# A change to a kernel

A Trainium2 kernel in raw Bass. Each change is traced through the code before it is run; then its result is given, and at the end why.

## The inputs

From the reference program:

~~~python
D_MODEL = 1024
BATCH = 1
SEQ = 256
DEPTH = 1
PLE_DIM = 256
D_POOL = 512
POOL_WINDOWS = (2, 4, 8, 16)
N_POOL_GROUPS = len(POOL_WINDOWS)
POOL_GROUP = D_POOL // N_POOL_GROUPS
D_ATTN = D_MODEL - D_POOL
N_HEADS = 8
HEAD_DIM = D_ATTN // N_HEADS
MOBA_BLOCK = 256
MOBA_TOPK = 3
Q_CHUNK = 32
NUM_BUCKETS = 32
MAX_DISTANCE = 128
D_FF = 2816
CONV_WIDTH = 3
EPS = 1e-6
D_IN = D_POOL + 3 * D_ATTN
DEPTH_2 = 2
CONV_WIDTH_2 = 512
CONV_K = 3
SWA_HEADS = 8
SWA_KV_HEADS = 2
SWA_HEAD_DIM = 64
WINDOW = 128
SWA_BLOCK = 128
GLA_HEADS = 4
GLA_DK = 64
GLA_DV = 128
GLA_GATE_RANK = 16
GLA_GATE_TAU = 16.0
GLA_CHUNK = 64
MLA_HEADS = 4
MLA_Q_RANK = 256
MLA_KV_RANK = 128
MLA_NOPE = 64
MLA_ROPE = 32
MLA_V = 128
MLA_BLOCK = 128
ROPE_THETA = 10000.0
D_FF_2 = ((-(-8 * D_MODEL // 3) + 255) // 256) * 256
ALPHA = (2.0 * DEPTH_2) ** 0.25
BETA = (8.0 * DEPTH_2) ** -0.25
LN_EPS = 1e-5
RMS_EPS = 1e-6
N_EVEN = (DEPTH_2 + 1) // 2
N_ODD = DEPTH_2 // 2
EVEN_IN = sum(EVEN_SPLITS)
def setup_inputs(seed=0):
    out = dict(first_inputs(seed))
    for name, value in second_inputs(seed + 1).items():
        if name != "x":
            out[name + "_2"] = value
    return out
def setup_inputs(seed=0):
    import zlib
    import numpy as np
    out = dict(_drawn_inputs(seed))
    spreads = {}
    factors = {'conv_b': 3.52,
     'ev_sinks_2': 8.0,
     'od_gla_w_gate_2': 3.902,
     'od_gla_b_gate_2': 8.0,
     'od_gla_norm_g_2': 8.0,
     'od_mla_q_norm_g_2': 8.0,
     'od_mla_kv_norm_g_2': 8.0}
    for name, (base, spread) in spreads.items():
        noise = np.random.default_rng([zlib.crc32(name.encode()), seed]).standard_normal(out[name].shape)
        drawn = base * np.exp(spread * noise) if base else spread * noise
        out[name] = __import__('jax').numpy.asarray(drawn.astype(out[name].dtype))
    for name, factor in factors.items():
        out[name] = (out[name] * factor).astype(out[name].dtype)
    return out
~~~

## The kernel

This version passes the check below. Parts that the changes do not touch are left out, as marked.

~~~python
from contextlib import ExitStack
import math
import numpy as np
import concourse.bass as bass
from concourse import mybir
F32 = mybir.dt.float32
F32R = mybir.dt.float32r
U8 = mybir.dt.uint8
ALU = mybir.AluOpType
ACT = mybir.ActivationFunctionType
AX_X = mybir.AxisListType.X
P = 128
SEQ = 256
D = 1024
NCH = D // P
PLE = 256
HEADS, DH = 8, 64
D_FF = 2816
NFF = D_FF // P
ALPHA = 4.0 ** 0.25
RMS_EPS, LN_EPS = 1e-6, 1e-5
BUCKETS, MAX_DISTANCE = 32, 128
GLA_H, GLA_CHUNK, GLA_TAU = 4, 64, 16.0
MLA_H, MLA_QK = 4, 96
NEG = -1e30
UNIT = 1024
SLOTS = 6
# ... lines 28 to 46 left out
N_VEC = _at
LEVELS = (0, 1, 2, 4, 8, 16, 32, 64)
class Cursor:
    def __init__(self):
        self.n, self.turn, self.per = 0, None, 0
    def at(self, more=0):
        n = self.n + more
        return n if self.turn is None else self.turn * self.per + n
    def enter(self, turn, per):
        self.turn, self.per, self.start = turn, per, self.n
    def leave(self, turns):
        assert self.n - self.start == self.per, (self.n, self.start, self.per)
        self.n, self.turn = self.start + self.per * turns, None
class Chain:
    def __init__(self, eng, sem):
        self.eng, self.sem, self.count = eng, sem, Cursor()
    def done(self, ins):
        self.count.n += 1
        return ins.then_inc(self.sem, 1)
    def settle(self):
        self.eng.wait_ge(self.sem, self.count.at())
def build(nc, d, out):
    with ExitStack() as ctx:
        def sb(name, shape, dt=F32):
            return ctx.enter_context(nc.sbuf_tensor(name, shape, dt))
        def sem(name):
            return ctx.enter_context(nc.semaphore(name))
        raw = sb("raw", [P, SLOTS, UNIT])
# ... lines 75 to 77 left out
        op_hi = sb("op_hi", [P, NCH, SEQ], F32R)
        op_lo = sb("op_lo", [P, NCH, SEQ], F32R)
        mix_hi = sb("mix_hi", [P, NCH, SEQ], F32R)
        mix_lo = sb("mix_lo", [P, NCH, SEQ], F32R)
        y = sb("y", [P, NCH, SEQ])
# ... lines 83 to 90 stand in the diff
        stat = sb("stat", [P, 2, 8])
        work = sb("work", [P, 17, SEQ])
        vec = sb("vec", [P, N_VEC])
# ... lines 94 to 100 stand in the diff
        invc = sb("invc", [P, 4, 16])
        masks = sb("masks", [P, 2, 384])
        rope = sb("rope", [P, SEQ])
        gmask = sb("gmask", [P, len(LEVELS), P], U8)
        scan0 = sb("scan0", [P, SEQ])
        pt = sb("pt", [P, 2, SEQ])
        ps = ctx.enter_context(nc.psum_tensor("ps", [P, 8, 512], F32))
        scratch = nc.dram_tensor("bias_rows", (HEADS, 384), F32, kind="Internal")
        gmask_f = proj[:, 12:16, :].rearrange("p a b -> p (a b)").rearrange("p (l k) -> p l k", l=len(LEVELS))
        skew = y
        strip = work[0:BUCKETS + 1, 15:17, 0:192]
        table = work[0:HEADS, 13:15, 0:192]
        pads = work[:, 0:13, :].rearrange("p a b -> p (a b)")[:, 0:12 * (16 + SEQ)] \
            .rearrange("p (k c t) -> p k c t", k=3, c=4)
        u_pad, pad_b, pad_c = pads[:, 0], pads[:, 1], pads[:, 2]
# ... lines 116 to 123 left out
        wide = bias[:, :, :].rearrange("p a b -> p (a b)")
        mq = wide[:, 0:1024].rearrange("p (h t) -> p h t", h=4)
# ... lines 126 to 144 stand in the diff
            return ps[:, b, c * SEQ:c * SEQ + SEQ]
        def acc(c):
            return chunk(c // 2, c % 2)
        def pair(t, i):
            return t[:, 2 * i:2 * i + 2, :]
        def bank2(b):
            return ps[:, b, :].rearrange("p (c t) -> p c t", c=2)
        def vcol(name, c, n=1):
            at = VEC[name] + c
            return vec[:, at:at + n]
        def fp(ap):
            return ap.bitcast(F32)
        def over(ap, n):
            return ap.unsqueeze(1).to_broadcast([ap.shape[0], n, ap.shape[1]])
# ... lines 159 to 165 stand in the diff
                at = [sp.snap(r * SLOTS + s) for s in range(SLOTS)]
                for s in range(SLOTS):
                    sp.wait_ge(S["split_done"], r * SLOTS + (s - SLOTS + 1))
                    sp.dma_start(raw[:, s, :], d["stream"][bass.ds(at[s], 1)].rearrange("a p n -> p (a n)")
                                 ).then_inc(raw_loaded[s], 16)
# ... lines 171 to 199 stand in the diff
            def take():
                pe.wait_ge(S["split_done"], unit.at(1))
# ... lines 202 to 209 left out
            def out_chunk(o, operand=None):
                s = take()
                for k in range(NCH):
                    if operand is not None and k % 2 == 0:
                        pe.wait_ge(S["operand_ready"], 4 * operand + k // 2 + 1)
                    w = slice(k * P, k * P + P)
                    m = three(o, w_hi[:, s, w], w_lo[:, s, w], op_hi[:, k, :], op_lo[:, k, :], k == 0, k == NCH - 1)
                given(m)
            def in_chunk(xh, xl, first, last):
                s = take()
                for c in range(NCH):
                    w = slice(c * P, c * P + P)
                    m = three(acc(c), w_hi[:, s, w], w_lo[:, s, w], xh, xl, first and c % 2 == 0, last,
                              skip_group_check=True)
# ... lines 224 to 236 left out
            def mean_over_features(b, src, ready):
                for piece in range(4):
# ... lines 239 to 247 stand in the diff
                    out_chunk(chunk(5 + 2 * c, 0))
                def down(c, j, first=False, last=False):
                    pe.wait_ge(S["h_ready"], j)
# ... lines 251 to 269 left out
            def attention(n, q, k, v, o, fillers, mixed):
# ... lines 271 to 297 left out
                for t in range(n + 2):
# ... lines 299 to 302 left out
                    for c in fillers[t]:
                        pe.wait_ge(S["mix_ready"], mixed + c + 1)
                        in_chunk(mix_hi[:, c, :], mix_lo[:, c, :], c == order[0], c == order[-1])
# ... lines 306 to 332 stand in the diff
            pe.wait_ge(S["evac"], EV_IN + 14)
            attention(
                HEADS,
                q=lambda h: proj[h % 2 * 64:h % 2 * 64 + 64, 4 + h // 2, :],
                k=lambda h: proj[h % 2 * 64:h % 2 * 64 + 64, 8 + h // 2, :],
# ... lines 338 to 358 stand in the diff
                out_chunk(chunk(c % 4, 0), 3)
            token_unit(128, op_hi, op_lo, 0, 8, True)
            pe.wait_ge(S["evac"], EV_EVEN + 19)
            attention(
# ... lines 363 to 365 left out
                v=lambda h, t: vtok[:, t, h % 2 * 64:h % 2 * 64 + 64],
# ... lines 367 to 376 stand in the diff
                if i:
                    pe.wait_ge(S["level_kept"], i)
# ... lines 379 to 385 stand in the diff
                        for t in range(2):
                            if m:
                                at = a * SEQ + t * P
# ... lines 389 to 393 left out
            for c in range(12):
                if c >= 4:
                    pe.wait_ge(S["evac"], EV_ODD + c - 3)
                if c == 8:
                    pe.wait_ge(S["evac"], EV_ODD + 3)
                    for a in range(2):
# ... lines 400 to 409 stand in the diff
            level(1, LEVELS[1])
# ... lines 411 to 443 left out
            for h in range(GLA_H):
# ... lines 445 to 447 left out
                pe.matmul(bank(6 + a, r * SEQ + P, P), v1, att[:, r, (2 * a + 1) * P:(2 * a + 2) * P],
                          start=True, stop=False)
# ... lines 450 to 460 stand in the diff
                q=lambda h: mq[0:MLA_QK, h, :], k=lambda h: mk[0:MLA_QK, h, :],
                v=lambda h, t: mv[:, t, h * P:h * P + P],
# ... lines 463 to 477 stand in the diff
                if split.turn is not None or split.n >= SLOTS:
                    act.wait_ge(S["units_done"], split.at(1 - SLOTS))
                act.activation(w_hi[:, s, :], raw[:, s, :], ACT.Copy).then_inc(S["split_hi_done"], 1)
                split.n += 1
# ... lines 482 to 485 left out
            def unit_done():
# ... lines 487 to 503 stand in the diff
                r = g % 2
# ... lines 505 to 525 left out
            def feed_forward(convolve, late=0):
# ... lines 527 to 562 left out
                step(ahead=not late)
# ... lines 564 to 626 stand in the diff
                copy_out(proj[:, c, :] if c < 16 else swa_k, chunk(c % 4, 0))
            step()
            unit_done()
            for t in range(2):
# ... lines 631 to 642 stand in the diff
                    act.wait_ge(S["decayed"], i - 1)
                act.activation(ge, gd, ACT.Exp, scale=1.0 / GLA_TAU).then_inc(S["decay_exp"], 1)
            for c in range(12):
# ... lines 646 to 649 left out
                if c == 4:
                    act.wait_ge(S["evac"], EV_ODD + 4)
# ... lines 652 to 659 stand in the diff
                    own.done(act.activation(ge, ge, ACT.Exp, scale=-1.0))
# ... lines 661 to 688 left out
            decay(8)
# ... lines 690 to 712 stand in the diff
                dve.tensor_tensor(w_lo[:, s, :], raw[:, s, :], fp(w_hi[:, s, :]), ALU.subtract
                                  ).then_inc(S["split_done"], 1)
                split.n += 1
# ... lines 716 to 719 left out
            def unit_done():
                dve.wait_ge(S["units_done"], unit.at())
# ... lines 722 to 746 stand in the diff
                        m = dve.tensor_scalar(y[:, c, :], acc(c), vcol(gain, c), None, ALU.mult)
                    if b < 3:
                        own.done(m)
                m.then_inc(S["acc_free"], 1)
# ... lines 751 to 764 stand in the diff
                                             ).then_inc(S["z_ready"], 1)
# ... lines 766 to 786 stand in the diff
                dve.tensor_tensor(lo, src, fp(hi), ALU.subtract).then_inc(S["mix_ready"], n)
# ... lines 788 to 824 left out
            def feed_forward(convolve, late=0):
# ... lines 826 to 864 left out
                    own.count.leave(turns)
# ... lines 866 to 878 stand in the diff
                    chained(dve.tensor_tensor(pad_b[:, :, 1:n], u_pad[:, :, 1:n], u_pad[:, :, 0:n - 1], ALU.add))
# ... lines 880 to 895 left out
            for g in range(4):
                src = chunk(6 + g // 2, g % 2)
                chained(dve.tensor_scalar(mix_hi[:, g, :], src, vcol("pool_scale", g), None, ALU.mult))
                dve.scalar_tensor_tensor(mix_lo[:, g, :], src, vcol("pool_scale", g), fp(mix_hi[:, g, :]),
                                         ALU.mult, ALU.subtract).then_inc(S["mix_ready"], 1)
# ... lines 901 to 914 stand in the diff
                step()
                dve.wait_ge(S["sig_done"], c + 1)
                chained(dve.tensor_tensor(sq[:, c, :], sq[:, c, :], acc(c), ALU.mult))
# ... lines 918 to 924 stand in the diff
                    dve.wait_ge(S["evac"], EV_EVEN + 12)
# ... lines 926 to 943 left out
            attention(HEADS, lambda h: masks[:, 1, :], DH ** -0.5, [0, 1, 1, 1, 1, 1, 1, 0, 1, 1], 2,
# ... lines 945 to 955 stand in the diff
            def quarters(t):
# ... lines 957 to 977 left out
            def decayed(i, m):
# ... lines 979 to 984 left out
                _, qr = halves(proj[:, 4:6, :].rearrange("p a t -> p (a t)"), m)
# ... lines 986 to 997 left out
            for c in range(12):
                step()
                if c == 8:
                    dve.wait_ge(S["gate_z"], 1)
# ... lines 1002 to 1010 stand in the diff
                    dve.scalar_tensor_tensor(y[:, 2, :], proj[:, 3, :], vcol("kv_g", 0), rinv[:, SEQ:512],
                                             ALU.mult, ALU.mult).then_inc(S["mla_normed"], 1)
# ... lines 1013 to 1057 left out
            dve.tensor_copy(cross[:, 1, :], bank(7, 0, SEQ)).then_inc(S["cross_kept"], 1)
            dve.wait_ge(S["mla_evac"], 3)
# ... lines 1060 to 1069 stand in the diff
                put_mix(2 * a, 2, o)
# ... lines 1071 to 1080 stand in the diff
    t = w.reshape(k // P, P, n // P, P)
# ... lines 1082 to 1097 left out
    parts = [units_of(w[:, 0:1536], "out"), token_units(w[:, 1536:]), units_of(i["w_out"][0], "in"),
             feed_forward_units(i["w_up"][0][:, :D_FF], i["w_up"][0][:, D_FF:], i["w_down"][0]),
             units_of(i["w_ple"][0], "in"), units_of(i["w_ple_gate"][0], "out")]
# ... lines 1101 to 1124 left out
    parts = [columns(i[n][0]) for n in ("g_mix_pre", "g_mix_post", "g_ffn_pre", "g_ffn_post", "pool_scale")]
# ... lines 1126 to 1138 left out
    strip = np.zeros((BUCKETS + 1, 384), np.float32)
    strip[bucket, np.arange(384)] = dist >= 0
    strip[BUCKETS] = np.where(dist >= 0, 0.0, NEG)
# ... lines 1142 to 1145 left out
    invc = np.stack([1.0 / np.minimum(np.arange(16) + 1, 2 ** (g + 1)) for g in range(4)])
    s, t = tok[:, None], tok[None, :]
    gmask = [(s == t)] + [(s // (2 * m) == t // (2 * m)) & (s % (2 * m) < m) & (t % (2 * m) >= m) for m in LEVELS[1:]]
# ... lines 1149 to 1151 left out
    rope = np.zeros((P, SEQ))
# ... lines 1153 to 1155 left out
            "invc": np.tile(invc[None], (P, 1, 1)), "masks": np.stack([causal, window], 1), "rope": rope,
            "gmask": np.stack(gmask, 1),
            "scan0": np.tile(((np.arange(SEQ) % GLA_CHUNK) != 0)[None], (P, 1))}
# ... lines 1159 to 1182 left out
~~~

## The check

Each version is built for the chip and then run in the instruction-level simulator with its race detector on. The run must end, and the outputs must be finite and agree with the reference within bounds. A version can fail by a data race, a semaphore race, a deadlock, NaN or inf, wrong values, a read of memory that it has not written, or a refusal by the build. The simulator fills memory that was never written with NaN and refuses most reads of bytes that still belong to an earlier tile.

## Change 1, to the kernel above

~~~diff
--- before.py
+++ after.py
@@ -83,8 +83,10 @@
         sq = sb("sq", [P, NCH, SEQ])
         proj = sb("proj", [P, 16, SEQ])
         vtok = sb("vtok", [P, 2, 512])
-        root = sb("root", [P, 512])
         rinv = sb("rinv", [P, 512])
+        tok_var = sb("tok_var", [P, 8])
+        tok_rinv = sb("tok_rinv", [P, 8])
+        minus_half = sb("minus_half", [P, 8])
         bias = sb("bias", [P, HEADS, 384])
         logit = sb("logit", [P, 2, 384])
         probT = sb("probT", [P, 2, 384])
@@ -94,7 +96,6 @@
         ident = sb("ident", [P, P])
         flip = sb("flip", [P, P])
         mean_w = sb("mean_w", [P, 3, P])
-        eps = sb("eps", [P, 2])
         wpool = sb("wpool", [P, 4, P])
         w_gate = sb("w_gate", [16, 256])
         rel = sb("rel", [BUCKETS + 1, HEADS])
@@ -126,19 +127,21 @@
         mk = wide[:, 1024:2048].rearrange("p (h t) -> p h t", h=4)
         mv = wide[:, 2048:3072].rearrange("p (t n) -> p t n", t=2)
         swa_k = y[:, 0, :]
-        names = """x_loaded consts_loaded pool_const table_ready table_copied table_stored skew_loaded
-            flip_done bias_copied split_hi_done split_done units_done sq_ready stat_done root_ready
+        names = """vec_loaded consts_loaded late_loaded pool_const table_ready table_copied table_stored skew_loaded
+            flip_done bias_copied split_hi_done split_done units_done sq_ready mean_done stat_done var_ready tok_rinv_ready spread_done bank6_read
             x_ready norm_fp norm_hi operand_ready acc_free z_ready centred evac
             pooled pool_mixed mix_ready scores_done logits_done shift_ready probs_done probs_scaled
-            probT_done probT_copied heads_done gate_scaled conv_done gate_act h_ready
+            probT_done probT_copied heads_done gate_scaled conv_done gate_act h_ready scaled
             p_hi_done p_split sig_done gate_z gate_zb softplus_done decay_ready decay_exp decayed
-            level_done level_kept cross_kept gla_out gla_sq gla_stat gla_root
-            mla_sq mla_stat mla_root mla_normed mla_hi mla_split rope_done mla_evac
-            act_step dve_step out_stored""".split()
+            level_done level_kept cross_kept gla_out gla_sq
+            mla_sq mla_normed rinv_ready mla_hi mla_split rope_done mla_evac
+            act_step dve_step result_ready out_stored""".split()
         S = {n: sem(n) for n in names}
         raw_loaded = [sem(f"raw_loaded_{s}") for s in range(SLOTS)]
         EV_IN, EV_EVEN, EV_ODD = 0, 14, 14 + 19
-        POOL_CONSTS, X_END = 9, 28
+        x_loaded = [sem(f"x_loaded_{i}") for i in range(4)]
+        POOL_CONSTS = 8
+        STATISTICS = (2, 2, 2, 2, 2, 2, 4, 8, 2, 2)
         def bank(b, a=0, n=512):
             return ps[:, b, a:a + n]
         def chunk(b, c):
@@ -159,7 +162,12 @@
         block = ctx.enter_context(nc.Block())
         @block.sync
         def _(sp):
-            for s in range(SLOTS):
+            sp.dma_start(vec[:], d["vec"]).then_inc(S["vec_loaded"], 16)
+            sp.dma_start(pair(x, 0), pair(d["x"], 0)).then_inc(x_loaded[0], 16)
+            sp.dma_start(raw[:, 0, :], d["stream"][0]).then_inc(raw_loaded[0], 16)
+            for i in range(1, 4):
+                sp.dma_start(pair(x, i), pair(d["x"], i)).then_inc(x_loaded[i], 16)
+            for s in range(1, SLOTS):
                 sp.dma_start(raw[:, s, :], d["stream"][s]).then_inc(raw_loaded[s], 16)
             rounds = UNITS // SLOTS
             with sp.Fori(1, rounds) as r:
@@ -171,29 +179,38 @@
             for v in range(rounds * SLOTS, UNITS):
                 sp.wait_ge(S["split_done"], v - SLOTS + 1)
                 sp.dma_start(raw[:, v % SLOTS, :], d["stream"][v]).then_inc(raw_loaded[v % SLOTS], 16)
-            sp.wait_ge(S["x_ready"], X_END)
-            sp.dma_start(out, x[:]).then_inc(S["out_stored"], 16)
-            sp.wait_ge(S["out_stored"], 16)
-        consts = [("rel", rel[:]), ("strip", strip), ("vec", vec[:]), ("flip", flip[:]), ("wpool", wpool[:]),
-                  ("ident", ident[:]), ("invc", invc[:]), ("masks", masks[:]), ("p", pt[:]), ("rope", rope[:]),
-                  ("gmask", gmask_f), ("scan0", scan0[:]), ("w_gate", w_gate[:])]
+            for i in range(4):
+                sp.wait_ge(S["result_ready"], i + 1)
+                sp.dma_start(pair(out, i), pair(x, i)).then_inc(S["out_stored"], 16)
+            sp.wait_ge(S["out_stored"], 64)
+        consts = [("rel", rel[:]), ("strip", strip), ("ident", ident[:]), ("flip", flip[:]), ("invc", invc[:]),
+                  ("wpool", wpool[:])]
+        late_consts = [("masks", masks[:]), ("p", pt[:]), ("rope", rope[:]), ("gmask", gmask_f),
+                       ("scan0", scan0[:]), ("w_gate", w_gate[:])]
         @block.gpsimd
         def _(pool):
+            def inverse_root(i):
+                n = STATISTICS[i]
+                pool.wait_ge(S["var_ready"], i + 1)
+                pool.tensor_tensor(tok_rinv[:, 0:n], tok_var[:, 0:n], minus_half[:, 0:n], ALU.pow
+                                   ).then_inc(S["tok_rinv_ready"], 1)
             pool.memset(mean_w[:, 0, :], 1.0 / D).then_inc(S["pool_const"], 1)
             pool.memset(mean_w[:, 1, :], 1.0 / 256).then_inc(S["pool_const"], 1)
             pool.memset(mean_w[:, 2, :], 1.0 / 128).then_inc(S["pool_const"], 1)
-            pool.memset(eps[:, 0:1], RMS_EPS).then_inc(S["pool_const"], 1)
-            pool.memset(eps[:, 1:2], LN_EPS).then_inc(S["pool_const"], 1)
+            pool.memset(minus_half[:], -0.5).then_inc(S["pool_const"], 1)
             pool.memset(pad_b[:, :, 0:16], 0.0).then_inc(S["pool_const"], 1)
             pool.memset(pad_c[:, :, 0:16], 0.0).then_inc(S["pool_const"], 1)
             pool.memset(u_pad[:, :, 0:16], 0.0).then_inc(S["pool_const"], 1)
-            pool.wait_ge(S["consts_loaded"], 16 * len(consts))
-            pool.tensor_copy(gmask[:], gmask_f).then_inc(S["pool_const"], 1)
             pool.wait_ge(S["table_copied"], 1)
             pool.dma_start(scratch.ap().rearrange("h (a b) -> h a b", a=2), table).then_inc(S["table_stored"], 16)
             pool.wait_ge(S["table_stored"], 16)
             pool.dma_start(skew[:], bass.AP(scratch, 0, [[1, P], [384, HEADS], [1, SEQ]])
                            ).then_inc(S["skew_loaded"], 16)
+            inverse_root(0)
+            pool.wait_ge(S["late_loaded"], 16 * len(late_consts))
+            pool.tensor_copy(gmask[:], gmask_f).then_inc(S["pool_const"], 1)
+            for i in range(1, len(STATISTICS)):
+                inverse_root(i)
         @block.tensor
         def _(pe):
             unit, sq_count, hidden, head_count = Cursor(), Cursor(), Cursor(), Cursor()
@@ -239,9 +256,35 @@
                     pe.wait_ge(S[ready], ready_base[ready] + piece + 1)
                     for c in (2 * piece, 2 * piece + 1):
                         m = pe.matmul(chunk(b, 0), mean_w[:, 0, :], src[:, c, :], start=c == 0, stop=c == NCH - 1)
-                m.then_inc(S["stat_done"], 1)
+                m.then_inc(S["mean_done"], 1)
                 ready_base[ready] += 4
             ready_base = {"sq_ready": 0, "z_ready": 0}
+            def token_means(b, cols):
+                parts = [(col, w, src) for col, w, chunks in cols for src in chunks]
+                for i, (col, w, src) in enumerate(parts):
+                    src = src() if callable(src) else src
+                    for t in range(2):
+                        m = pe.matmul(ps[:, b, col + t:col + t + 1], src[:, t * P:t * P + P], mean_w[:, w, 0:1],
+                                      start=i + t == 0, stop=i + 1 == len(parts), skip_group_check=True)
+                m.then_inc(S["stat_done"], 1)
+            def square_mean(b):
+                def src(c):
+                    if c % 2 == 0:
+                        pe.wait_ge(S["sq_ready"], ready_base["sq_ready"] + c // 2 + 1)
+                    return sq[:, c, :]
+                token_means(b, [(0, 0, [lambda c=c: src(c) for c in range(NCH)])])
+                ready_base["sq_ready"] += 4
+            def spread(places):
+                spreads[0] += 1
+                pe.wait_ge(S["tok_rinv_ready"], spreads[0])
+                for i, (col, b, at) in enumerate(places):
+                    m = pe.matmul(bank(b, at, P), tok_rinv[:, col:col + 1].to_broadcast([P, P]), ident[:],
+                                  start=True, stop=True)
+                m.then_inc(S["spread_done"], 1)
+            spreads = [0]
+            def mean_square(b):
+                square_mean(b)
+                spread([(0, b, SEQ), (1, b, SEQ + P)])
             def feed_forward(operand):
                 def up(c, wait=None):
                     out_chunk(chunk(4 + 2 * c, 0), wait)
@@ -306,27 +349,32 @@
                     if 1 <= t <= n:
                         values(t - 1)
                 head_count.n += n
-            pe.wait_ge(S["consts_loaded"], 16 * len(consts))
-            pe.wait_ge(S["pool_const"], POOL_CONSTS)
-            pe.matmul(ps[0:HEADS, 7, 0:384], rel[:], strip, start=True, stop=True).then_inc(S["table_ready"], 1)
-            mean_over_features(6, sq, "sq_ready")
-            pe.wait_ge(S["skew_loaded"], 16)
-            for h in range(HEADS):
+            def bias_tile(h):
                 if h >= 4:
                     pe.wait_ge(S["bias_copied"], h - 3)
+                else:
+                    pe.wait_ge(S["evac"], EV_IN + 9 + h)
                 pe.matmul(bank(h % 4, 0, P), flip[:], skew[:, h, P:SEQ], start=True, stop=True)
                 pe.matmul(bank(h % 4, P, SEQ), flip[:], skew[:, h, :], start=True, stop=True
                           ).then_inc(S["flip_done"], 1)
             for c in range(12):
-                if c < 4:
-                    pe.wait_ge(S["bias_copied"], 5 + c)
-                else:
+                if c >= 4:
                     pe.wait_ge(S["evac"], EV_IN + c - 3)
                 out_chunk(chunk(c % 4, 0), 0 if c == 0 else None)
+                if c == 0:
+                    pe.wait_ge(S["pool_const"], 4)
+                    square_mean(6)
+                    pe.wait_ge(S["consts_loaded"], 16 * len(consts))
+                    pe.matmul(ps[0:HEADS, 7, 0:384], rel[:], strip, start=True, stop=True
+                              ).then_inc(S["table_ready"], 1)
+                if c == 1:
+                    spread([(0, 6, SEQ), (1, 6, SEQ + P)])
+            pe.wait_ge(S["skew_loaded"], 16)
             for i in range(4):
                 token_unit(512, op_hi, op_lo, 2 * i, 2, i == 3)
+                bias_tile(2 * i)
+                bias_tile(2 * i + 1)
             pe.wait_ge(S["pooled"], 1)
-            pe.wait_ge(S["root_ready"], 1)
             for g in range(4):
                 m = pe.matmul(chunk(6 + g // 2, g % 2), wpool[:, g, :], proj[:, g, :], start=True, stop=True)
             m.then_inc(S["pool_mixed"], 1)
@@ -338,21 +386,19 @@
                 v=lambda h, t: vtok[:, t, h * 64:h * 64 + 64],
                 o=lambda h: (h % 2 * 64, 4 + h // 2 if h % 2 == 0 else None),
                 fillers=[[], [0], [1], [2], [3], [4], [5], [], [6], [7]], mixed=0)
-            mean_over_features(4, sq, "sq_ready")
-            mean_over_features(5, sq, "sq_ready")
-            pe.wait_ge(S["root_ready"], 3)
+            mean_square(4)
+            mean_square(5)
             pe.wait_ge(S["acc_free"], 1)
             feed_forward(1)
-            mean_over_features(4, sq, "sq_ready")
+            mean_square(4)
             pe.wait_ge(S["acc_free"], 2)
             pe.wait_ge(S["p_split"], 1)
             for c in range(2):
                 in_chunk(p_hi[:, c, :], p_lo[:, c, :], c == 0, c == 1)
-            pe.wait_ge(S["root_ready"], 4)
             for c in range(NCH):
                 if c >= 4:
                     pe.wait_ge(S["sig_done"], c - 3)
-                out_chunk(chunk(4 + c % 4, 0), 2)
+                out_chunk(chunk(4 + (c + 1) % 4, 0), 2)
             for c in range(17):
                 if c >= 4:
                     pe.wait_ge(S["evac"], EV_EVEN + c - 3)
@@ -367,10 +413,10 @@
                 o=lambda h: (h % 2 * 64, 12 + h // 2 if h % 2 == 0 else None),
                 fillers=[[], [0], [1], [2], [3], [4], [5], [], [6], [7]], mixed=8)
             mean_over_features(4, y, "z_ready")
-            mean_over_features(5, sq, "sq_ready")
+            mean_square(5)
             feed_forward(4)
             mean_over_features(4, y, "z_ready")
-            mean_over_features(5, sq, "sq_ready")
+            mean_square(5)
             def level(i, m):
                 if m:
                     pe.wait_ge(S["decayed"], i)
@@ -379,7 +425,7 @@
                 else:
                     pe.wait_ge(S["evac"], EV_ODD + 8)
                     pe.wait_ge(S["gate_zb"], 1)
-                    pe.wait_ge(S["mla_root"], 1)
+                    pe.wait_ge(S["rinv_ready"], 1)
                 for a in range(2):
                     for h in range(2):
                         r = slice(h * 64, h * 64 + 64)
@@ -400,10 +446,9 @@
                         m = pe.matmul(chunk(7, a), w_gate[:, a * P:a * P + P], proj[0:16, 2, :], start=True, stop=True)
                     m.then_inc(S["gate_z"], 1)
                     pe.wait_ge(S["mla_sq"], 1)
-                    pe.matmul(chunk(6, 0), mean_w[:, 1, :], sq[:, 4, :], start=True, stop=False)
-                    pe.matmul(chunk(6, 0), mean_w[:, 1, :], sq[:, 5, :], start=False, stop=True)
-                    pe.matmul(chunk(6, 1), mean_w[:, 2, :], sq[:, 6, :], start=True, stop=True
-                              ).then_inc(S["mla_stat"], 1)
+                    token_means(6, [(0, 1, [sq[:, 4, :], sq[:, 5, :]]), (2, 2, [sq[:, 6, :]])])
+                if c == 9:
+                    spread([(i, 6, i * P) for i in range(4)])
                 if c == 10:
                     level(0, LEVELS[0])
                 out_chunk(chunk(c % 4, 0), 5)
@@ -450,11 +495,10 @@
                 m = pe.matmul(bank(6 + a, r * SEQ + P, P), v0, cross[:, r, a * P:a * P + P], start=False, stop=True)
             m.then_inc(S["gla_out"], 1)
             pe.wait_ge(S["mla_evac"], 3)
-            for a in range(2):
-                pe.wait_ge(S["gla_sq"], a + 1)
-                pe.matmul(bank(4 + a), mean_w[:, 2, :], sq[:, 2 * a:2 * a + 2, :], start=True, stop=True
-                          ).then_inc(S["gla_stat"], 1)
-            pe.wait_ge(S["gla_root"], 2)
+            pe.wait_ge(S["gla_sq"], 2)
+            token_means(4, [(2 * h, 2, [sq[:, h, :]]) for h in range(GLA_H)])
+            spread([(2 * h + t, 4 + h // 2, h % 2 * SEQ + t * P) for h in range(GLA_H) for t in range(2)])
+            pe.wait_ge(S["mix_ready"], 20)
             pe.wait_ge(S["rope_done"], 1)
             attention(
                 MLA_H,
@@ -463,15 +507,15 @@
                 o=lambda h: (0, 20 + h),
                 fillers=[[], [0], [1], [2], [3], [4, 5, 6, 7]], mixed=16)
             mean_over_features(4, y, "z_ready")
-            mean_over_features(5, sq, "sq_ready")
+            mean_square(5)
             feed_forward(6)
             mean_over_features(4, y, "z_ready")
-            mean_over_features(5, sq, "sq_ready")
+            mean_square(5)
             assert unit.n == UNITS
         @block.scalar
         def _(act):
             own = Chain(act, S["act_step"])
-            unit, split, stats, roots, sq_n, xs, ops, hidden, head_count, evac = (Cursor() for _ in range(10))
+            unit, split, head_count, hidden = (Cursor() for _ in range(4))
             def split_hi():
                 s, turn = split.n % SLOTS, split.n // SLOTS
                 act.wait_ge(raw_loaded[s], 16 * turn + 16 if split.turn is None else split.turn * 16 + (16 * turn + 16))
@@ -487,17 +531,19 @@
                 act.wait_ge(S["units_done"], unit.at())
             def squares(i, src):
                 act.activation(pair(sq, i), src, ACT.Square).then_inc(S["sq_ready"], 1)
-            def take_root(b, e, n=SEQ):
-                stats.n += 1
-                act.wait_ge(S["stat_done"], stats.n)
-                act.activation(root[:, 0:n], bank(b, 0, n), ACT.Sqrt, bias=eps[:, e:e + 1]).then_inc(S["root_ready"], 1)
             def operand_hi(src, ready):
                 for i in range(4):
-                    act.wait_ge(S[ready], xs.n + i + 1 if ready == "x_ready" else ops_fp[0] + i + 1)
+                    act.wait_ge(S[ready], seen[ready] + i + 1)
                     act.activation(pair(op_hi, i), pair(src, i), ACT.Copy).then_inc(S["norm_hi"], 1)
-                if ready == "norm_fp":
-                    ops_fp[0] += 4
-            ops_fp = [0]
+                seen[ready] += 4
+            seen = {"x_ready": 0, "norm_fp": 0, "scaled": 0}
+            def operand_hi_plus(shift, layer):
+                for i in range(4):
+                    act.wait_ge(S["scaled"], seen["scaled"] + i + 1)
+                    for c in (2 * i, 2 * i + 1):
+                        m = act.activation(op_hi[:, c, :], sq[:, c, :], ACT.Identity, bias=vcol(shift, layer * 8 + c))
+                    m.then_inc(S["norm_hi"], 1)
+                seen["scaled"] += 4
             def copy_out(dst, src, func=ACT.Copy, scale=1.0):
                 act.activation(dst, src, func, scale=scale).then_inc(S["evac"], 1)
             def probs(g, sink=None):
@@ -564,63 +610,60 @@
                 step(ahead=not late)
                 hidden.n = j0 + NFF
             def layer_norm_squares():
-                stats.n += 1
                 for i in range(4):
                     act.wait_ge(S["centred"], ln[0] * 4 + i + 1)
                     squares(i, pair(y, i))
                 ln[0] += 1
-                take_root(5, 1)
             ln = [0]
-            act.dma_start(x[:], d["x"]).then_inc(S["x_loaded"], 16)
             for name, ap in consts:
                 act.dma_start(ap, d[name]).then_inc(S["consts_loaded"], 16)
-            act.wait_ge(S["x_loaded"], 16)
+            act.wait_ge(S["vec_loaded"], 16)
+            for i in range(4):
+                act.wait_ge(x_loaded[i], 16)
+                for c in (2 * i, 2 * i + 1):
+                    m = act.activation(op_hi[:, c, :], x[:, c, :], ACT.Copy, scale=vcol("g_mix_pre", c))
+                m.then_inc(S["norm_hi"], 1)
+                if i == 0:
+                    split_hi()
+            for _ in range(3):
+                split_hi()
             for i in range(4):
                 squares(i, pair(x, i))
-            for _ in range(4):
-                split_hi()
-            act.wait_ge(S["pool_const"], POOL_CONSTS)
-            take_root(6, 0)
-            operand_hi(sq, "norm_fp")
-            for h in range(HEADS):
-                act.wait_ge(S["flip_done"], h + 1)
-                act.activation(bias[:, h, :], bank(h % 4, 0, 384), ACT.Copy).then_inc(S["bias_copied"], 1)
+            for name, ap in late_consts:
+                act.dma_start(ap, d[name]).then_inc(S["late_loaded"], 16)
             for c in range(12):
                 step()
-                unit_done()
-                copy_out(u_pad[:, c, 16:] if c < 4 else proj[:, c, :], chunk(c % 4, 0))
             for i in range(4):
                 step()
+                for h in (2 * i, 2 * i + 1):
+                    act.wait_ge(S["flip_done"], h + 1)
+                    act.activation(bias[:, h, :], bank(h % 4, 0, 384), ACT.Copy).then_inc(S["bias_copied"], 1)
             unit_done()
             for t in range(2):
-                copy_out(vtok[:, t, :], bank(4 + t))
+                copy_out(vtok[:, t, :], bank(4 + t), scale=tok_rinv[:, t:t + 1])
             attention(HEADS, [0, 1, 1, 1, 1, 1, 1, 0, 1, 1])
             unit_done()
             for b in range(4):
                 squares(b, bank2(b))
-            take_root(4, 0)
             for i in range(4):
                 act.wait_ge(S["x_ready"], i + 1)
                 squares(i, pair(x, i))
-            xs.n += 4
-            take_root(5, 0)
+            seen["x_ready"] += 4
             operand_hi(sq, "norm_fp")
+            act.wait_ge(S["late_loaded"], 16 * len(late_consts))
             act.activation(p_hi, pt[:], ACT.Copy).then_inc(S["p_hi_done"], 1)
             feed_forward(True)
             unit_done()
             for b in range(4):
                 squares(b, bank2(b))
-            take_root(4, 0)
             operand_hi(x, "x_ready")
-            xs.n += 4
             step()
             step()
             for c in range(NCH):
                 step()
                 unit_done()
-                act.activation(sq[:, c, :], chunk(4 + c % 4, 0), ACT.Sigmoid).then_inc(S["sig_done"], 1)
+                act.activation(sq[:, c, :], chunk(4 + (c + 1) % 4, 0), ACT.Sigmoid).then_inc(S["sig_done"], 1)
             operand_hi(x, "x_ready")
-            xs.n += 4
             for c in range(17):
                 step()
                 unit_done()
@@ -631,12 +674,10 @@
                 copy_out(vtok[:, t, 0:P], bank(4 + t, 0, P))
             attention(HEADS, [0, 1, 1, 1, 1, 1, 1, 0, 1, 1], sink=lambda h: h // 2 + 4 * (h % 2))
             layer_norm_squares()
-            operand_hi(x, "x_ready")
-            xs.n += 4
+            operand_hi_plus("ln_mix_b", 0)
             feed_forward(False)
             layer_norm_squares()
-            operand_hi(x, "x_ready")
-            xs.n += 4
+            operand_hi_plus("ln_ffn_b", 0)
             def decay(i):
                 act.wait_ge(S["decay_ready"], i)
                 if i > 1:
@@ -652,8 +693,6 @@
                     own.done(act.activation(sq[:, 4:6, :], proj[:, 0:2, :], ACT.Square))
                     act.activation(sq[:, 6, :], proj[:, 3, :], ACT.Square).then_inc(S["mla_sq"], 1)
                 if c == 8:
-                    act.wait_ge(S["mla_stat"], 1)
-                    act.activation(root[:], bank(6), ACT.Sqrt, bias=eps[:, 0:1]).then_inc(S["mla_root"], 1)
                     act.wait_ge(S["gate_zb"], 1)
                     own.done(act.activation(ge, gd, ACT.Abs))
                     own.settle()
@@ -690,23 +729,17 @@
             act.wait_ge(S["gla_out"], 1)
             for a in range(2):
                 act.activation(pair(sq, a), bank2(6 + a), ACT.Square).then_inc(S["gla_sq"], 1)
-            for a in range(2):
-                act.wait_ge(S["gla_stat"], a + 1)
-                if a:
-                    act.wait_ge(S["mix_ready"], 18)
-                act.activation(root[:], bank(4 + a), ACT.Sqrt, bias=eps[:, 0:1]).then_inc(S["gla_root"], 1)
             attention(MLA_H, [0, 1, 1, 1, 1, 4])
             layer_norm_squares()
-            operand_hi(x, "x_ready")
-            xs.n += 4
+            operand_hi_plus("ln_mix_b", 1)
             feed_forward(False, late=2)
             layer_norm_squares()
             assert unit.n == UNITS and split.n == UNITS, (unit.n, split.n)
         @block.vector
         def _(dve):
             own = Chain(dve, S["dve_step"])
-            unit, split, roots, ops, hidden, head_count, ln = (Cursor() for _ in range(7))
-            hi_n, means, sqs = [0], [0], [4]
+            unit, split, stats, hidden, head_count, ln = (Cursor() for _ in range(6))
+            hi_n, means, sqs, acc_n = [0], [0], [4], [0]
             def split_lo():
                 s = split.n % SLOTS
                 dve.wait_ge(S["split_hi_done"], split.at(1))
@@ -722,25 +755,40 @@
             def chained(ins):
                 own.done(ins)
                 own.settle()
-            def invert_root(n=SEQ):
-                roots.n += 1
-                dve.wait_ge(S["root_ready"], roots.n)
-                chained(dve.reciprocal(rinv[:, 0:n], root[:, 0:n]))
-            def operand_lo(src):
+            def hand_statistic(b, eps):
+                n = STATISTICS[stats.n]
+                stats.n += 1
+                dve.wait_ge(S["stat_done"], stats.n)
+                if stats.n > 1:
+                    dve.wait_ge(S["tok_rinv_ready"], stats.n - 1)
+                dve.tensor_scalar(tok_var[:, 0:n], bank(b, 0, n), eps, None, ALU.add).then_inc(S["var_ready"], 1)
+            def inverse_root(b, eps):
+                hand_statistic(b, eps)
+                dve.wait_ge(S["spread_done"], stats.n)
+                return chunk(b, 1)
+            def lo_piece(i, src):
+                hi_n[0] += 1
+                dve.wait_ge(S["norm_hi"], hi_n[0])
+                if callable(src):
+                    for c in (2 * i, 2 * i + 1):
+                        m = src(c)
+                else:
+                    m = dve.tensor_tensor(pair(op_lo, i), pair(src, i), fp(pair(op_hi, i)), ALU.subtract)
+                m.then_inc(S["operand_ready"], 1)
+            def with_lo(piece, src):
                 for i in range(4):
-                    dve.wait_ge(S["norm_hi"], hi_n[0] + i + 1)
-                    dve.tensor_tensor(pair(op_lo, i), pair(src, i), fp(pair(op_hi, i)), ALU.subtract
-                                      ).then_inc(S["operand_ready"], 1)
-                hi_n[0] += 4
+                    piece(i)
+                    if i:
+                        lo_piece(i - 1, src)
+                lo_piece(3, src)
             def pre_norm(gain):
-                invert_root()
-                for i in range(4):
+                r = inverse_root(5, RMS_EPS)
+                def piece(i):
                     for c in (2 * i, 2 * i + 1):
-                        m = dve.scalar_tensor_tensor(sq[:, c, :], x[:, c, :], vcol(gain, c), rinv[:, 0:SEQ],
-                                                     ALU.mult, ALU.mult)
+                        m = dve.scalar_tensor_tensor(sq[:, c, :], x[:, c, :], vcol(gain, c), r, ALU.mult, ALU.mult)
                     m.then_inc(S["norm_fp"], 1)
-                operand_lo(sq)
-            def post_norm(gain):
+                with_lo(piece, sq)
+            def post_norm(gain, operand):
                 for b in range(4):
                     dve.wait_ge(S["sq_ready"], sqs[0] + b + 1)
                     for c in (2 * b, 2 * b + 1):
@@ -751,14 +799,16 @@
                 acc_n[0] += 1
                 dve.wait_ge(S["acc_free"], acc_n[0])
                 sqs[0] += 8
-                invert_root()
-                for i in range(4):
-                    own.done(dve.tensor_tensor(pair(y, i), pair(y, i), over(rinv[:, 0:SEQ], 2), ALU.mult))
-                own.settle()
-                for i in range(4):
+                r = over(inverse_root(4, RMS_EPS), 2)
+                def piece(i):
+                    chained(dve.tensor_tensor(pair(y, i), pair(y, i), r, ALU.mult))
                     dve.tensor_tensor(pair(x, i), pair(x, i), pair(y, i), ALU.add).then_inc(S["x_ready"], 1)
-            acc_n = [0]
-            def layer_norm(gain, shift, layer):
+                if operand:
+                    with_lo(piece, x)
+                else:
+                    for i in range(4):
+                        piece(i)
+            def layer_norm(gain, shift, layer, final=False):
                 l0 = ln.n
                 for b in range(4):
                     dve.scalar_tensor_tensor(pair(y, b), pair(x, b), ALPHA, bank2(b), ALU.mult, ALU.add
@@ -766,21 +816,36 @@
                 ln.n += 4
                 means[0] += 1
                 dve.wait_ge(S["z_ready"], ln.n)
-                dve.wait_ge(S["stat_done"], stat_at[means[0] - 1])
+                dve.wait_ge(S["mean_done"], means[0])
                 for i in range(4):
                     dve.tensor_tensor(pair(y, i), pair(y, i), over(chunk(4, 0), 2), ALU.subtract
                                       ).then_inc(S["centred"], 1)
-                invert_root()
+                r = inverse_root(5, LN_EPS)
                 dve.wait_ge(S["centred"], ln.n)
-                for i in range(4):
-                    own.done(dve.tensor_tensor(pair(y, i), pair(y, i), over(rinv[:, 0:SEQ], 2), ALU.mult))
-                own.settle()
-                for i in range(4):
+                def piece(i):
                     for c in (2 * i, 2 * i + 1):
-                        m = dve.tensor_scalar(x[:, c, :], y[:, c, :], vcol(gain, layer * 8 + c),
-                                              vcol(shift, layer * 8 + c), ALU.mult, ALU.add)
-                    m.then_inc(S["x_ready"], 1)
-            stat_at = [5, 7, 9, 11]
+                        m = dve.scalar_tensor_tensor(sq[:, c, :], y[:, c, :], vcol(gain, layer * 8 + c), r,
+                                                     ALU.mult, ALU.mult)
+                    m.then_inc(S["scaled"], 1)
+                    scaled_n[0] += 1
+                def rest(c):
+                    return dve.scalar_tensor_tensor(op_lo[:, c, :], sq[:, c, :], vcol(shift, layer * 8 + c),
+                                                    fp(op_hi[:, c, :]), ALU.add, ALU.subtract)
+                def shifted(i):
+                    for c in (2 * i, 2 * i + 1):
+                        m = dve.tensor_scalar(x[:, c, :], sq[:, c, :], vcol(shift, layer * 8 + c), None, ALU.add)
+                    return m
+                if final:
+                    for i in range(4):
+                        piece(i)
+                        dve.wait_ge(S["scaled"], scaled_n[0])
+                        shifted(i).then_inc(S["result_ready"], 1)
+                else:
+                    with_lo(piece, rest)
+                    for i in range(4):
+                        own.done(shifted(i))
+                    own.settle()
+            scaled_n = [0]
             def put_mix(c, n, src, hi_scale=None):
                 hi, lo = mix_hi[:, c:c + n, :], mix_lo[:, c:c + n, :]
                 chained(dve.tensor_copy(hi, src))
@@ -866,13 +931,30 @@
                 step(ahead=not late)
                 step(ahead=not late)
                 hidden.n = j0 + NFF
-            dve.wait_ge(S["table_ready"], 1)
-            dve.tensor_copy(table, ps[0:HEADS, 7, 0:384].rearrange("h (a b) -> h a b", a=2)).then_inc(S["table_copied"], 1)
-            for _ in range(4):
+            for i in range(4):
+                hi_n[0] += 1
+                dve.wait_ge(S["norm_hi"], hi_n[0])
+                for c in (2 * i, 2 * i + 1):
+                    m = dve.scalar_tensor_tensor(op_lo[:, c, :], x[:, c, :], vcol("g_mix_pre", c), fp(op_hi[:, c, :]),
+                                                 ALU.mult, ALU.subtract)
+                m.then_inc(S["operand_ready"], 1)
+                if i == 0:
+                    split_lo()
+            for _ in range(3):
                 split_lo()
-            pre_norm("g_mix_pre")
             for c in range(16):
                 step()
+                if c == 0:
+                    hand_statistic(6, RMS_EPS)
+                    dve.wait_ge(S["table_ready"], 1)
+                    dve.tensor_copy(table, ps[0:HEADS, 7, 0:384].rearrange("h (a b) -> h a b", a=2)
+                                    ).then_inc(S["table_copied"], 1)
+                    dve.wait_ge(S["spread_done"], 1)
+                    chained(dve.tensor_copy(rinv[:, 0:SEQ], chunk(6, 1)))
+                if c < 12:
+                    unit_done()
+                    dve.tensor_tensor(u_pad[:, c, 16:] if c < 4 else proj[:, c, :], chunk(c % 4, 0), rinv[:, 0:SEQ],
+                                      ALU.mult).then_inc(S["evac"], 1)
                 if c == 5:
                     dve.wait_ge(S["evac"], EV_IN + 4)
                     n = 16 + SEQ
@@ -901,14 +983,13 @@
             dve.wait_ge(S["bias_copied"], HEADS)
             attention(HEADS, lambda h: bias[:, h, :], DH ** -0.5, [0, 1, 1, 1, 1, 1, 1, 0, 1, 1], 2)
             unit_done()
-            post_norm("g_mix_post")
+            post_norm("g_mix_post", False)
             pre_norm("g_ffn_pre")
             dve.wait_ge(S["p_hi_done"], 1)
             dve.tensor_tensor(p_lo, pt[:], fp(p_hi), ALU.subtract).then_inc(S["p_split"], 1)
             feed_forward(True)
             unit_done()
-            post_norm("g_ffn_post")
-            operand_lo(x)
+            post_norm("g_ffn_post", True)
             step()
             step()
             for c in range(NCH):
@@ -918,7 +999,8 @@
                 m = dve.tensor_tensor(x[:, c, :], x[:, c, :], sq[:, c, :], ALU.add)
                 if c % 2:
                     m.then_inc(S["x_ready"], 1)
-            operand_lo(x)
+            for i in range(4):
+                lo_piece(i, x)
             for c in range(18):
                 step()
                 if c == 13:
@@ -945,11 +1027,9 @@
                       sink=lambda h: h // 2 + 4 * (h % 2))
             unit_done()
             layer_norm("ln_mix_g", "ln_mix_b", 0)
-            operand_lo(x)
             feed_forward(False)
             unit_done()
             layer_norm("ln_ffn_g", "ln_ffn_b", 0)
-            operand_lo(x)
             def halves(t, m):
                 v = t.rearrange("p (g r) -> p g r", r=2 * m)
                 return v[:, :, 0:m], v[:, :, m:2 * m]
@@ -1002,9 +1082,11 @@
                     own.done(dve.tensor_scalar(gd[:, 0:SEQ], chunk(7, 0), vcol("b_gate", 0), None, ALU.add))
                     dve.tensor_scalar(gd[:, SEQ:512], chunk(7, 1), vcol("b_gate", 1), None, ALU.add
                                       ).then_inc(S["gate_zb"], 1)
+                    hand_statistic(6, RMS_EPS)
                 if c == 9:
-                    dve.wait_ge(S["mla_root"], 1)
-                    chained(dve.reciprocal(rinv[:], root[:]))
+                    dve.wait_ge(S["spread_done"], stats.n)
+                    dve.tensor_copy(rinv[:], bank(6)).then_inc(S["rinv_ready"], 1)
+                    dve.wait_ge(S["rinv_ready"], 1)
                     for j in range(2):
                         own.done(dve.scalar_tensor_tensor(y[:, j, :], proj[:, j, :], vcol("q_g", j), rinv[:, 0:SEQ],
                                                           ALU.mult, ALU.mult))
@@ -1060,10 +1142,13 @@
             own.settle()
             dve.wait_ge(S["cross_kept"], 1)
             dve.sem_inc(S["rope_done"], 1)
+            hand_statistic(4, RMS_EPS)
+            dve.wait_ge(S["spread_done"], stats.n)
             for a in range(2):
-                dve.wait_ge(S["gla_root"], a + 1)
-                chained(dve.reciprocal(rinv[:], root[:]))
                 o = pair(sq, a)
+                if a:
+                    dve.wait_ge(S["mix_ready"], 18)
+                chained(dve.tensor_copy(rinv[:], bank(4 + a)))
                 chained(dve.scalar_tensor_tensor(o, bank2(6 + a), vcol("gla_g", 0), rinv[:].rearrange("p (c t) -> p c t", c=2),
                                                  ALU.mult, ALU.mult))
                 chained(dve.tensor_tensor(o, o, proj[:, 8 + 2 * a:10 + 2 * a, :], ALU.mult))
@@ -1071,10 +1156,9 @@
             attention(MLA_H, lambda h: masks[:, 0, :], MLA_QK ** -0.5, [0, 1, 1, 1, 1, 4], 1)
             unit_done()
             layer_norm("ln_mix_g", "ln_mix_b", 1)
-            operand_lo(x)
             feed_forward(False, late=2)
             unit_done()
-            layer_norm("ln_ffn_g", "ln_ffn_b", 1)
+            layer_norm("ln_ffn_g", "ln_ffn_b", 1, final=True)
             assert unit.n == UNITS and split.n == UNITS, (unit.n, split.n)
 def units_of(w, per_chunk):
     k, n = w.shape
~~~

### Trace

1. The hunks, in order.
- SBUF: `root` and `eps` go; `tok_var`, `tok_rinv`, `minus_half` [P, 8] come.
- Semaphores: `mean_done`, `var_ready`, `tok_rinv_ready`, `spread_done`, `scaled`, `rinv_ready`, `result_ready` and others. `POOL_CONSTS` becomes 8; `STATISTICS` has ten entries.
- sync: `vec`, then `x` in four pieces; the output in four pieces.
- gpsimd: `inverse_root` by `ALU.pow`; the `gmask` copy moves later.
- tensor: `token_means`, `square_mean`, `spread`, `mean_square`; bias tiles move among the token units; `(c + 1) % 4` for the gate banks; new MLA and GLA statistics.
- scalar: roots go; `op_hi` is made from `x` times gain; `operand_hi_plus`; `vtok` scaled by `tok_rinv`.
- vector: `hand_statistic`, `with_lo`, a layer norm through `sq`, evacuation of the first twelve chunks, final `result_ready`.

2. Start. ACT waits `vec_loaded` and `x_loaded[i]` and writes `op_hi` as `x` times gain. DVE waits `norm_hi` 1..4, then writes `op_lo`; its reads of `x` and `vec` are ordered through ACT. Four splits give `split_done` 4, so PE has units 0 to 3. The root per token is applied afterwards to a linear product, which is the same mathematics: tokens lie on the free axis of `proj` (`rinv[:, 0:SEQ]`) and on the partitions of `vtok` (`tok_rinv[:, t:t + 1]`).

3. Does the start deadlock? PE: chunk 0, `pool_const` 4, `square_mean(6)`, `consts_loaded`, table, chunk 1, `spread`. DVE at c=0: `hand_statistic` (`stat_done` 1, `var_ready` 1), `table_copied`, then `spread_done` 1. Pool: `table_copied`, the DMA, `table_stored`, `skew_loaded` issued but not awaited, then `inverse_root(0)`. Every wait is fed by an earlier item; PE needs no `evac` until c=4. It closes.

4. Is `token_means` right in PSUM? `start=i + t == 0` clears the bank's written bits once; column 1 finds its bit clear and overwrites, and later parts on the same columns add. That is the idiom in the Trainium skill's PSUM page for groups on disjoint columns. The output is [tokens, 1]. `spread` has lhsT `tok_rinv` column broadcast and `ident` moving, so out[m, n] = `tok_rinv[n]` on all partitions. Its later `start=True` clears bits, not data, and DVE has already read the statistic. For MLA, columns 0..3 go to offsets 0, 128, 256, 384, which match `rinv[:, 0:SEQ]` and `rinv[:, SEQ:512]`. For GLA, column 2h+t goes to bank 4+h//2, offset h%2*256+t*128, which matches `sq[:, h, :]`.

5. Pool reads `minus_half`, written by its own memset. Is a completion wait missing? `var_ready` 1 follows `stat_done`, which follows PE's `pe.wait_ge(S["pool_const"], 4)`, and the fourth increment is that memset. Ordered by semaphores. `tensor_tensor` touches SBUF only, and the added eps keeps the base positive. The Trainium skill does not say whether pow is allowed there; a small risk stays.

6. The zero pads: the waits on 9 in PE and ACT are removed, and DVE at c=5 reads `u_pad[:, :, 0:n - 1]` with only an `evac` wait. What orders the memsets (increments 5 to 7)? DVE waited `spread_done` 1, PE `tok_rinv_ready` 1, which Pool's later instruction raises. The Trainium skill's GPSIMD page has each core work in order and an instruction complete when all eight are done, so the later completion covers the memsets. It closes, by engine order rather than count. The `gmask` copy reads `proj` 12..15 before Pool's second `inverse_root`, and `tok_rinv_ready` 2 precedes the even layer's writes there.

7. `evac` now has two incrementers: DVE for 1..12, ACT for 13, 14. Can ACT go early? `bias_tile(3)` waits `evac` 12, and ACT's `vtok` copies follow `flip_done` 8. Closed. Tile h<4 waits 9+h, the evacuation of chunk 8+h in bank h; h=4 waits `bias_copied` 1. Attention's fillers write banks 0..3 after `evac` 14, which follows ACT's bias copies.

8. `tok_rinv` reuse: Pool's second write needs `var_ready` 2, after attention has used `vtok`. Later, DVE passes `spread_done` before each next `hand_statistic`; `tok_var` is guarded by `tok_rinv_ready` n-1. The order of the statistics is first, post, pre, post, two layer norms, MLA 4, GLA 8, two layer norms: it matches `STATISTICS`.

9. DVE now reads the root from PSUM while PE may start the next product. `pre_norm`, and `layer_norm` where a `feed_forward` follows: r is in bank 5; `up(0)` writes bank 4 and waits through `operand_ready` piece 4 at k=6, and piece 3 is read by then; only afterwards does its second `out_chunk` write bank 5. `post_norm("g_ffn_post", True)`: r is in bank 4; the following chunks go to banks 5, 6, 7, then 4, and c=0 has waited all four pieces. The rotation closes this. ACT's sigmoid uses the same expression, and c=4 waits `sig_done` 1 for bank 5.

10. `x_ready` counts: 4 after the first post norm, 8 after the second, 12 after the PLE; ACT's `seen` follows 4, 8, 12, and the layer norms use `scaled` on both sides. Each one-piece `norm_hi` matches one `hi_n`. `sq_ready` bases grow by 4 per `square_mean`, and DVE's `sqs` is 4 then 12.

11. Layer norm through `sq`: PE's reads of `sq` precede `stat_done`; ACT adds the shift after `scaled`; `shifted` reads after `norm_hi` or an explicit wait. New hazard: after the second layer norm, DVE still reads `sq[:, 4:6]` in `shifted`, and ACT at c=4 squares into it. Units 0 to 3 of that stage may be split already, but unit 4 is split by DVE's `step()` after `own.settle()`. If ACT has passed unit 4 it is ordered. Lines 646 to 649 are left out; the neighbouring loop is `step()`, `unit_done()`, copy, which would give that order. No printed line shows a fault.

12. GLA: `hand_statistic(4)` is n=8; a=1 waits `mix_ready` 18, DVE's own 16+2, protecting `rinv`; PE waits 20 before attention reuses banks 4 and 5. The PE statistics come before that wait, so there is no cycle. `level(0)` waits `rinv_ready` before bank 6 is overwritten.

13. Final: `result_ready` 1..4 each follows both writes of a pair, and the four DMAs total 64. SBUF shrinks (2056 bytes out, 96 in).

14. Weighing: no failure is shown. The riskiest new access is PSUM r read during the next product; it is closed by the k=6 `operand_ready` wait and by the bank rotation. What remains is pow on Pool, the pads by engine order, and `sq` at c=4. The forecast is a pass.

Verdict before the run: it passes the check (chance of passing: 80 in 100).

### Result

The version passed the check.

## Why change 1 passed

A near version failed with a data race:

~~~text
RaceCondition: Single-core race (core 0)
WRITE(x) without proper synchronization with prior op READ(x) which is Activation instruction #214, but this WRITE is only synchronized with Activation instructions through #213.
Prior Instruction I-4909 : ACT Activation wait:S[x_ready]>=1 out=[dt.float32r@op_hi_set:[[2048, 128], [1, 512]]] in=[dt.float32@x_set:[[2048, 128], [1, 512]], 0, 1, 0] func=ActivationFunctionType.Copy  update:S[norm_hi]++1
Current Instruction I-6053 : DVE TensorTensor wait:S[dve_step]>=130 out=[dt.float32@x_set:[[2048, 128], [1, 512]]] in=[dt.float32@x_set:[[2048, 128], [1, 512]], dt.float32@y_set:[[2048, 128], [1, 512]]] op=AluOpType.add  update:S[x_ready]++1
~~~

From that version to this one (the hunks that bear on the fault; 2 others are left out):

~~~diff
--- before.py
+++ after.py
@@ -532,17 +532,17 @@
             def squares(i, src):
                 act.activation(pair(sq, i), src, ACT.Square).then_inc(S["sq_ready"], 1)
-            def operand_hi(src, ready, seen=[0, 0]):
-                k = ready == "x_ready"
+            def operand_hi(src, ready):
                 for i in range(4):
-                    act.wait_ge(S[ready], seen[k] + i + 1)
+                    act.wait_ge(S[ready], seen[ready] + i + 1)
                     act.activation(pair(op_hi, i), pair(src, i), ACT.Copy).then_inc(S["norm_hi"], 1)
-                seen[k] += 4
-            def operand_hi_plus(shift, layer, seen=[0]):
+                seen[ready] += 4
+            seen = {"x_ready": 0, "norm_fp": 0, "scaled": 0}
+            def operand_hi_plus(shift, layer):
                 for i in range(4):
-                    act.wait_ge(S["scaled"], seen[0] + i + 1)
+                    act.wait_ge(S["scaled"], seen["scaled"] + i + 1)
                     for c in (2 * i, 2 * i + 1):
                         m = act.activation(op_hi[:, c, :], sq[:, c, :], ACT.Identity, bias=vcol(shift, layer * 8 + c))
                     m.then_inc(S["norm_hi"], 1)
-                seen[0] += 4
+                seen["scaled"] += 4
             def copy_out(dst, src, func=ACT.Copy, scale=1.0):
                 act.activation(dst, src, func, scale=scale).then_inc(S["evac"], 1)
@@ -649,4 +649,5 @@
                 act.wait_ge(S["x_ready"], i + 1)
                 squares(i, pair(x, i))
+            seen["x_ready"] += 4
             operand_hi(sq, "norm_fp")
             act.wait_ge(S["late_loaded"], 16 * len(late_consts))
~~~

The riskiest spot is ACT's count of `x_ready`, which the change rewrites from `xs.n` to `seen`. DVE raises `x_ready` four times in the first `post_norm`, to 4, four in the second, to 8, and four in the PLE gate, to 12. ACT consumes the first four directly, in the loop that waits `i + 1` and squares `x`, not through `operand_hi`. The line `seen["x_ready"] += 4` after that loop accounts for them. So `operand_hi(x, "x_ready")` after the second `post_norm` waits for 5 to 8, and the next call for 9 to 12.

The near version has no such line, and its hidden default list is advanced only inside `operand_hi`. Its copy therefore waits for 1, as the message prints: `ACT Activation wait:S[x_ready]>=1`. The first `post_norm` had already met that. The DVE `TensorTensor` add that writes `x` and raises `x_ready` (I-6053) is then unordered with the ACT read (I-4909): the copy can take `x` before the second update. The rule, from the code and the message: a wait orders a read after a new write only if its threshold exceeds the count that was reached before that write. Before the change, `xs.n += 4` after the same squares loop did this work.

The trace in hindsight. The forecast was right. Step 10 decided it: "ACT's `seen` follows 4, 8, 12" is the fact whose absence sank the near version, recounted as four direct, then four and four through `operand_hi`. The step closed the count without quoting `seen["x_ready"] += 4`, and step 14 ranked other accesses as riskier.

One reason in step 12 is wrong, though its conclusion stands: the wait on `mix_ready` 18 is not what protects `rinv`, because the `chained` `scalar_tensor_tensor` that reads `rinv` has settled before the next turn copies into it. 

Step 11 rested on left-out lines and a guess at `step()`. The pass settles, for the simulator, the doubts over pow on Pool, the zero pads and `sq` at c=4; for the chip they stay not run.

To carry over. When a change moves a hand-kept semaphore count into a helper, list every wait on that semaphore made outside the helper and check that the count is advanced for each, by recounting the first threshold the helper uses afterwards.
